# A change to a kernel

A Trainium2 kernel in Tile. Each change is traced through the code before it is run; then its result is given, and at the end why.

## The inputs

From the reference program:

~~~python
D_MODEL = 1024
BATCH = 1
SEQ = 256
DEPTH = 4
N_MIXERS = 4
HEAD_DIM = 64
RMS_EPS = 1e-6
NEG_INF = -1e30
TINY = 1e-30
Q_BLOCK = 128
A_HEADS = D_MODEL // HEAD_DIM
A_KV_HEADS = A_HEADS // 4
A_GROUP = A_HEADS // A_KV_HEADS
A_CMP_BLOCK = 32
A_CMP_STRIDE = 16
A_CMP_HIDDEN = 4 * HEAD_DIM
A_SEL_BLOCK = 64
A_SEL_TOPK = 16
A_WINDOW = 512
A_Q_BLOCK = 64
A_FORCE_BONUS = 1e3
A_SPLITS = (A_HEADS * HEAD_DIM,) + (A_KV_HEADS * HEAD_DIM,) * 6 + (3 * A_HEADS, D_MODEL)
A_IN = sum(A_SPLITS)
B_HEADS = D_MODEL // (2 * HEAD_DIM)
B_IN = 4 * D_MODEL
C_PATTERNS = ((128, 1), (512, 4), (2048, 16))
C_GROUPS = 3
C_HEADS = 4
C_V_DIM = D_MODEL // C_HEADS
C_Q_BLOCK = 64
C_IN = 2 * C_GROUPS * C_HEADS * HEAD_DIM + 2 * D_MODEL
D_HEADS = D_MODEL // HEAD_DIM
D_IN = 4 * D_MODEL
DEPTH_2 = 1
GRID_W = 64
NA_HEADS = 8
NA_HEAD_DIM = 64
NA_WIN_ROWS_MAX = 8
NA_WIN_COLS = 16
NA_WIDTH = NA_HEADS * NA_HEAD_DIM
MLA_HEADS = 8
MLA_Q_RANK = 256
MLA_KV_RANK = 128
MLA_NOPE_DIM = 64
def setup_inputs(seed=0):
    out = dict(first_inputs(seed))
    for name, value in second_inputs(seed + 1).items():
        if name != "x":
            out[name + "_2"] = value
    return out
def setup_inputs(seed=0):
    import zlib
    import numpy as np
    out = dict(_drawn_inputs(seed))
    spreads = {}
    factors = {'a_cmp_pos_k': 3.764,
     'b_lambda': 3.749,
     'b_sub_gain': 3.378,
     'b_ada_2': 4.562,
     'g_norm1_2': 8.0,
     'w_in_2': 3.036,
     'g_na_q_2': 8.0,
     'g_na_k_2': 8.0,
     'na_rpb_2': 8.0,
     'g_q_lat_2': 8.0,
     'w_uq_2': 8.0,
     'g_kv_lat_2': 8.0,
     'w_ukv_2': 4.933,
     'g_mla_q_2': 8.0,
     'g_mla_k_2': 8.0,
     'w_proj_na_2': 4.07,
     'w_proj_mla_2': 4.943,
     'w_out_2': 3.256,
     'g_norm2_2': 32.714,
     'e_bias_2': 12.843}
    for name, (base, spread) in spreads.items():
        noise = np.random.default_rng([zlib.crc32(name.encode()), seed]).standard_normal(out[name].shape)
        drawn = base * np.exp(spread * noise) if base else spread * noise
        out[name] = jnp.asarray(drawn.astype(out[name].dtype))
    for name, factor in factors.items():
        out[name] = (out[name] * factor).astype(out[name].dtype)
    return out
~~~

## The kernel

This version passes the check below. Parts that the changes do not touch are left out, as marked.

~~~python
import math
from contextlib import ExitStack
import numpy as np
import concourse.bass as bass
import concourse.tile as tile
from concourse import mybir
from concourse._compat import with_exitstack
F32 = mybir.dt.float32
F32R = mybir.dt.float32r
I32 = mybir.dt.int32
BF16 = mybir.dt.bfloat16
AF = mybir.ActivationFunctionType
OP = mybir.AluOpType
AX = mybir.AxisListType
PSUM = bass.MemoryType.PSUM
P = 128
S = 256
D = 1024
KT = D // P
# ... lines 20 to 22 left out
E = 64
LAM_INIT = 0.8 - 0.6 * math.exp(-0.3)
EXP_SET = "natural_log_exp_and_others"
def cols_chunk(w, cols, k0=0, nk=8):
    c = w[k0 * P:(k0 + nk) * P][:, cols]
    return c.reshape(nk, P, c.shape[1]).transpose(1, 0, 2).reshape(P, -1)
def rng(a, n):
    return np.arange(a, a + n)
def chunk_table():
    t = []
    def add(name, key, cols, k0=0, nk=8):
        t.append((name, key, np.asarray(cols), k0, nk))
    def w_out(key, n):
        for half in range(2):
# ... lines 37 to 54 left out
    for key, okey in (("b_w_in", "b_w_out"), ("c_w_in", "c_w_out"), ("d_w_in", "d_w_out")):
# ... lines 56 to 77 left out
    for k0 in (0, 4):
# ... lines 79 to 81 left out
    for i in range(2):
        add("ukv", "w_ukv_2", rng(512 * i, 512), 0, 1)
    for i in range(2):
        add("pna", "w_proj_na_2", rng(512 * i, 512), 0, 4)
# ... lines 86 to 93 stand in the diff
    for c in t:
        r.append(c)
        if c[1][0] in "bcd" and ada and c[0] in "kvz":
# ... lines 97 to 118 stand in the diff
    x["w_exp"] = np.concatenate([eg.reshape(E, P, 2048), eu.reshape(E, P, 2048), ed.reshape(E, P, 2048)], axis=2)
    x["x"] = g["x"].reshape(2, P, D)
    x["pos"] = np.ascontiguousarray(g["positions_2"].reshape(2, P).T)
    def col(a):
        return a.reshape(-1, P).T
    x["cols"] = np.concatenate([
# ... lines 125 to 132 left out
        col(g["g_q_lat_2"].reshape(-1)),
        col(g["g_kv_lat_2"].reshape(-1)),
        np.tile(g["g_mla_q_2"].reshape(-1), 2)[:P].reshape(P, 1),
        np.tile(g["g_mla_k_2"].reshape(-1), 2)[:P].reshape(P, 1),
# ... lines 137 to 143 stand in the diff
    x["w2v"] = cols_chunk(wkey("a_cmp_w2_v", g), rng(0, 64), 0, 2)
    rq, cq = np.divmod(np.arange(P), 64)
    j = np.arange(-2, 4)
    ck = np.arange(64)
# ... lines 148 to 153 left out
def constants():
# ... lines 155 to 168 left out
        t.append(np.where((dc >= 0) & (n < 15), dc, big))
    t.append(np.where(p >= 31, 1.0, 0.0))
    cs = np.clip(np.arange(P) % 64 - 8, 0, 48)[:, None]
    ck = np.arange(64)[None, :]
# ... lines 173 to 178 stand in the diff
    return [float(np.float32(2.0 ** (-8.0 * (i + 1) / n))) for i in range(n)]
def pi_parts():
    parts, r = [], 2 * math.pi
    for _ in range(4):
# ... lines 183 to 187 left out
class Kernel:
    NHL = 3
    NRAW = 2
    def __init__(self, ctx, tc, ins, out, stop=None):
        self.ctx, self.tc, self.nc = ctx, tc, tc.nc
        self.ins, self.out, self.stop = ins, out, stop
        nc = self.nc
        self.const = ctx.enter_context(tc.tile_pool(name="const", bufs=1))
        self.keep = ctx.enter_context(tc.tile_pool(name="keep", bufs=1))
# ... lines 197 to 202 stand in the diff
    def acc(self):
        return self.bank("acc", 2)
    def copy(self, out, in_, eng=None):
        if eng is None:
            self.flip ^= 1
            eng = "av"[self.flip]
        if eng == "a":
            self.nc.scalar.activation(out, in_, AF.Copy)
        else:
            self.nc.vector.tensor_copy(out, in_)
    def split(self, hi, lo, src):
        self.nc.scalar.activation(hi, src, AF.Copy)
        self.nc.vector.tensor_tensor(lo, src, hi.bitcast(F32), OP.subtract)
    def rstd(self, ss, n, scale, tag):
        nc = self.nc
        v = self.sm.tile([P, 3 * n], F32, tag="rs" + tag, name="rs" + tag)
        v, r, t = v[:, :n], v[:, n:2 * n], v[:, 2 * n:3 * n]
        nc.vector.tensor_scalar(v, ss, scale, EPS, op0=OP.mult, op1=OP.add)
        nc.scalar.activation(r, v, AF.Ln)
        nc.scalar.activation(r, r, AF.Exp, scale=-0.5)
        nc.vector.tensor_mul(t, r, r)
        nc.vector.tensor_mul(t, t, v)
        nc.vector.tensor_scalar(t, t, -0.5, 1.5, op0=OP.mult, op1=OP.add)
        nc.vector.tensor_mul(t, r, t)
        return t
    def stream_init(self):
# ... lines 229 to 239 stand in the diff
            return
# ... lines 241 to 251 stand in the diff
    def stream_split(self):
        i = self.n_split
        if i >= len(CHUNKS):
            return
        name, _, cols, k0, nk = CHUNKS[i]
        n = nk * len(cols)
        raw = self.raw.pop(i)
# ... lines 259 to 262 left out
        else:
            hi = self.wp.tile([P, self.CH], F32R, tag="hi", name=f"hi{i}", bufs=self.NHL)
            lo = self.wp.tile([P, self.CH], F32R, tag="lo", name=f"lo{i}", bufs=self.NHL)
# ... lines 266 to 268 left out
    def get(self, name):
        while CHUNKS[self.n_get][0] == "ada":
            self.n_get += 1
        i = self.n_get
        assert CHUNKS[i][0] == name, (CHUNKS[i][0], name)
        while len(self.hl) < self.NHL - 1 and self.n_split < len(CHUNKS):
            self.stream_split()
        self.n_get += 1
        return self.hl.pop(i)
    def ada(self, c0, k0, w):
        nc = self.nc
        for k in range(4):
            sc = self.sc[:, k0 + k:k0 + k + 1]
            if k0 + k == 0:
                self.macc = self.modp.tile([P, 512], F32, tag="macc", name="macc", bufs=1)
                nc.vector.tensor_scalar(self.macc, w[:, k, :], sc, None, op0=OP.mult)
            else:
                nc.vector.scalar_tensor_tensor(self.macc, w[:, k, :], sc, self.macc, op0=OP.mult, op1=OP.add)
        if k0 == 0:
# ... lines 288 to 299 stand in the diff
            cs = slice(c0 // P, c0 // P + 4)
            nc.vector.tensor_tensor(self.mcol[:, cs], b[:, 0:4], self.bada_col[:, cs], OP.add)
    def proj_t(self, name, x, evac, nct=2):
        hi, lo = self.get(name)
        nk = hi.shape[1]
        for c0 in range(0, hi.shape[2] // P, 2):
            a = self.acc()
            av = a.rearrange("p (i t) -> p i t", i=2)
# ... lines 308 to 316 left out
    def proj_n(self, names, x, evac):
        a, k0 = [], 0
        for nn, name in enumerate(names):
            hi, lo = self.get(name)
            nk, n = hi.shape[1], hi.shape[2]
            for tt in range(2):
                if nn == 0:
                    a.append(self.acc())
                for k in range(nk):
                    for j, (w, u) in enumerate(((hi, 0), (hi, 1), (lo, 0))):
                        self.nc.tensor.matmul(a[tt][:, :n], x[u][:, k0 + k, tt * P:(tt + 1) * P], w[:, k, :],
                                              start=(nn == 0 and k == 0 and j == 0),
                                              stop=(nn == len(names) - 1 and k == nk - 1 and j == 2))
                    yield 3 * (n / 2.4 + 3)
                if nn == len(names) - 1:
                    evac(tt, a[tt][:, :n])
            k0 += nk
    def drain(self, *gens):
        for g in gens:
            for _ in g:
                pass
# ... lines 338 to 347 left out
        for _ in bg:
# ... lines 349 to 359 left out
    def pre_norm(self, layer):
# ... lines 361 to 364 left out
        for tt in range(2):
            ss = self.sm.tile([P, 1], F32, tag="ss", name="ss")
            sq = self.rowp.tile([P, D], BF16, tag="sq", name="sq", bufs=1)
# ... lines 368 to 372 left out
    def u_tiles(self):
        self.x = [self.keep.tile([P, KT, S], F32R, tag=f"x{i}", name=f"x{i}") for i in range(2)]
    def transpose_u(self, tt, u):
        for j in range(2):
            b = self.bank("t", 2)
            for k in range(4):
                self.nc.tensor.transpose(b[:, k * P:(k + 1) * P], u[:, (4 * j + k) * P:(4 * j + k + 1) * P], self.ident)
            d = lambda t: t[:, 4 * j:4 * j + 4, tt * P:(tt + 1) * P]
            self.split(d(self.x[0]), d(self.x[1]), b.rearrange("p (k t) -> p k t", k=4))
    def out_proj(self, gt, rms):
        def half(hf):
# ... lines 384 to 387 left out
    def post_norm_evac(self, layer):
# ... lines 389 to 392 left out
        def evac(tt, hf, a):
            if hf == 0:
                st[tt] = (self.rowp.tile([P, 512], F32, tag="y0", name="y0", bufs=2),
                          self.sm.tile([P, 2], F32, tag="ss2", name="ss2"))
            y0, ss = st[tt]
            sq = self.rowp.tile([P, D], BF16, tag="sq", name="sq", bufs=1)
# ... lines 399 to 402 left out
            s = self.sm.tile([P, 1], F32, tag="ss", name="ss")
# ... lines 404 to 411 left out
    def late_pools(self):
        self.gp = self.scope.enter_context(self.tc.tile_pool(name="gp", bufs=1))
        self.lp2 = self.lp
        self.ap_ = self.scope.enter_context(self.tc.tile_pool(name="ap", bufs=1))
    def gt_tiles(self):
        return [self.gp.tile([P, KT, S], F32R, tag=f"g{i}", name=f"g{i}") for i in range(2)]
    def neg_bias(self, src, slope, n=S):
# ... lines 419 to 429 left out
    def setup(self):
        nc, ins = self.nc, self.ins
# ... lines 432 to 435 left out
        def take(w):
            nonlocal o
            o += w
            return cst[:, o - w:o]
        self.ident = take(P)
        self.dist = take(S)
        self.pat = [take(S) for _ in range(3)]
        self.tri = take(P)
        self.neg1 = take(P)
        self.cdist = [take(16) for _ in range(2)]
# ... lines 446 to 451 stand in the diff
        o = 0
        def tk(w):
            nonlocal o
            o += w
            return col[:, o - w:o]
        self.c_col, self.bada_col, self.g1_col, self.g2_col = tk(8), tk(48), tk(8), tk(8)
# ... lines 458 to 461 left out
        self.ones = self.const.tile([P, P], F32, name="ones")
        nc.gpsimd.memset(self.ones, 1.0)
        self.sc = self.const.tile([P, 8], F32, name="sc")
# ... lines 465 to 468 left out
        for _ in range(self.NRAW):
            self.stream_dma()
    def layer_a(self):
# ... lines 472 to 480 left out
        ctx = ExitStack()
# ... lines 482 to 486 left out
        def compress(i, nm, pos):
            xt = cp.tile([P, 4, S], F32, tag="xt", name="xt")
            def evac(c0, a):
                for ct in range(2):
                    for b in range(2):
                        h = 2 * ct + b
                        src = a[b * 64:(b + 1) * 64, ct, :]
                        nc.scalar.activation(xt[0:64, h, :], src, AF.Copy)
                        nc.vector.tensor_copy(xt[64:128, h, 0:S - 1], src[:, 1:S])
            self.drain(self.proj_t(nm, self.x, evac))
            blk = cp.tile([P, 16, 60], F32, tag="blk", name="blk")
            for h in range(4):
                s0 = xt[:, h, :]
                src = bass.AP(tensor=s0.tensor, offset=s0.offset, ap=[s0.ap[0], [2, 16], [16, 15]])
# ... lines 501 to 506 left out
        def hidden(i, nm, both):
            a = self.acc()
            for half in range(2):
                hi, lo = self.get(nm)
# ... lines 511 to 518 left out
        bv = compress(1, "vc", self.posv)
        hidden(0, "w1k", bk)
        hidden(1, "w1v", bv)
        def evac_k(br):
            def f(c0, a):
                for ct in range(2):
                    for b in range(2):
                        g = 2 * ct + b
                        src = a[b * 64:(b + 1) * 64, ct, :]
# ... lines 528 to 530 left out
        self.drain(self.proj_t("ks", self.x, evac_k(0)), self.proj_t("kw", self.x, evac_k(1)))
# ... lines 532 to 536 left out
        self.drain(self.proj_n(["vs"], self.x, evac_v(0)), self.proj_n(["vw"], self.x, evac_v(1)))
# ... lines 538 to 551 left out
        src = a[:64, 0:60].rearrange("p (g n) -> p g n", g=4)
# ... lines 553 to 565 left out
        self.drain(*[self.proj_t("z", self.x, evac_z(i)) for i in range(4)])
# ... lines 567 to 626 left out
            pt = self.ap_.tile([P, 2, 2, 4, P], F32, tag="pt", name="pt", bufs=1)
# ... lines 628 to 657 left out
        self.drain(self.proj_t("q", self.x, evac_q(0)))
        y0, y1 = self.out_proj(gt, self.post_norm_evac(0))
        bg = self.chain(*[self.proj_t("q", self.x, evac_q(g)) for g in range(1, 4)])
        for g in range(4):
# ... lines 662 to 664 left out
            else:
                self.drain(fg)
        self.drain(y0, y1)
    def layer_b(self):
# ... lines 669 to 677 left out
        lt = self.lp.tile([P, 2, 64], F32, name="lt")
# ... lines 679 to 692 left out
        self.drain(*[self.proj_t("k", self.x, evac_k(i)) for i in range(4)])
        self.drain(*[self.proj_n(["v"], self.x, evac_v(i)) for i in range(4)])
        self.drain(*[self.proj_n(["z"], self.x, evac_z(i)) for i in range(4)])
        nc.scalar.preload_act_table_set(EXP_SET)
        for tt in range(2):
# ... lines 698 to 734 left out
            pt = self.ap_.tile([P, 3, P], F32, tag="pt", name="pt", bufs=2)
# ... lines 736 to 744 left out
            ob = self.ap_.tile([P, 2, P], F32, tag="ob", name="ob", bufs=2)
# ... lines 746 to 758 left out
        self.drain(self.proj_t("q", self.x, evac_q(0)))
        y0, y1 = self.out_proj(gt, self.post_norm_evac(1))
        for i in range(4):
# ... lines 762 to 764 left out
            else:
                self.drain(fg)
        self.drain(y0, y1)
    def layer_c(self):
# ... lines 769 to 774 left out
        self.drain(*[self.proj_t("k", self.x, (lambda i: lambda c0, a: self.copy(kT[:, 2 * i:2 * i + 2, :], a))(i)) for i in range(3)])
        self.drain(*[self.proj_n(["v"], self.x, (lambda i: lambda tt, a: self.copy(vn[:, tt, 256 * i:256 * i + 256], a))(i)) for i in range(4)])
        self.drain(*[self.proj_t("z", self.x, (lambda i: lambda c0, a: nc.scalar.activation(zs[:, 2 * i:2 * i + 2, :], a, AF.Silu))(i)) for i in range(4)])
# ... lines 778 to 819 left out
            pt = self.ap_.tile([P, 384], F32, tag="pt", name="pt", bufs=3)
# ... lines 821 to 833 left out
        self.drain(self.proj_t("q", self.x, evac_q(0)), self.proj_t("q", self.x, evac_q(1)))
        y0, y1 = self.out_proj(gt, self.post_norm_evac(2))
        for i in range(2):
# ... lines 837 to 839 left out
            else:
                self.drain(fg)
        self.drain(y0, y1)
    def layer_d(self):
# ... lines 844 to 847 left out
        self.drain(*[self.proj_t("k", self.x, (lambda i: lambda c0, a: self.copy(kT[:, 2 * i:2 * i + 2, :], a))(i)) for i in range(4)])
        self.drain(*[self.proj_n(["v"], self.x, (lambda i: lambda tt, a: self.copy(vn[:, tt, 256 * i:256 * i + 256], a))(i)) for i in range(4)])
        self.drain(*[self.proj_t("z", self.x, (lambda i: lambda c0, a: nc.scalar.activation(zs[:, 2 * i:2 * i + 2, :], a, AF.Silu))(i)) for i in range(4)])
# ... lines 851 to 898 left out
        self.drain(self.proj_t("q", self.x, evac_q(0)))
        y0, y1 = self.out_proj(gt, self.post_norm_evac(3))
        for i in range(4):
# ... lines 902 to 904 left out
            else:
                self.drain(fg)
        self.drain(y0, y1)
# ... lines 908 to 931 left out
        half = self.const.tile([P, 1], F32, name="half")
# ... lines 933 to 935 left out
        nc.scalar.activation(self.cos, n, AF.Sin, scale=-1.0, bias=half)
    def mod_norm(self, gain, i):
        nc = self.nc
        shift = self.mcol[:, 24 * i:24 * i + 8]
        g = self.sm.tile([P, 8], F32, tag="mg", name="mg")
        nc.vector.scalar_tensor_tensor(g, self.mcol[:, 24 * i + 8:24 * i + 16], 1.0, gain, op0=OP.add, op1=OP.mult)
        self.u_tiles()
        for tt in range(2):
            ss = self.sm.tile([P, 1], F32, tag="ss", name="ss")
            sq = self.rowp.tile([P, D], BF16, tag="sq", name="sq", bufs=1)
            nc.scalar.activation(sq, self.h[:, tt, :], AF.Square, accum_out=ss)
            r = self.rstd(ss, 1, 1.0 / D, "p")
            u = self.rowp.tile([P, D], F32, tag="scr", name="scr", bufs=1)
            nc.vector.tensor_scalar(u, self.h[:, tt, :], r, None, op0=OP.mult)
            for j in range(2):
                b = self.bank("t", 2)
                f = self.rowp.tile([P, 4, P], F32, tag="mf", name="mf", bufs=2)
                for k in range(4):
                    kk = 4 * j + k
                    nc.tensor.transpose(b[:, k * P:(k + 1) * P], u[:, kk * P:(kk + 1) * P], self.ident)
                for k in range(4):
                    kk = 4 * j + k
                    nc.vector.tensor_scalar(f[:, k], b[:, k * P:(k + 1) * P], g[:, kk:kk + 1], shift[:, kk:kk + 1],
                                            op0=OP.mult, op1=OP.add)
                d = lambda t: t[:, 4 * j:4 * j + 4, tt * P:(tt + 1) * P]
                self.split(d(self.x[0]), d(self.x[1]), f)
    def head_norm(self, x, n, dim, tag):
        nc = self.nc
        sq = self.ap_.tile([P, n, dim], F32, tag="hsq", name="hsq", bufs=1)
        nc.scalar.activation(sq, x, AF.Square)
        ss = self.sm.tile([P, n], F32, tag="hss" + tag, name="hss")
# ... lines 967 to 973 left out
        x1, x2 = x[:, :, 0:16], x[:, :, 16:32]
# ... lines 975 to 981 left out
    def block_2(self):
        nc = self.nc
        self.mod_norm(self.g1_col, 0)
        sg = self.lp.tile([P, 16, S], F32, name="sg")
        yn = [self.lp.tile([P, 4, S], F32R, name=f"yn{i}") for i in range(2)]
        ym = [self.lp.tile([P, 4, S], F32R, name=f"ym{i}") for i in range(2)]
        scope = ExitStack()
        self.lp2 = scope.enter_context(self.tc.tile_pool(name="na", bufs=1))
        self.ap_ = scope.enter_context(self.tc.tile_pool(name="nap", bufs=1))
# ... lines 991 to 999 left out
        self.drain(*[self.proj_t("gate", self.x, evac_g(i)) for i in range(8)])
# ... lines 1001 to 1015 left out
        for i in range(2):
            self.drain(self.proj_n(["nq"], self.x, evac_qk(i, qT, qg[:, 0:1])))
        for i in range(2):
            self.drain(self.proj_n(["nk"], self.x, evac_qk(i, kT, self.gnak)))
        for i in range(2):
            self.drain(self.proj_n(["nv"], self.x, (lambda i: lambda tt, a: self.copy(vn[:, tt, 256 * i:256 * i + 256], a))(i)))
# ... lines 1022 to 1038 left out
            pt = self.ap_.tile([P, 2, S], F32, tag="pt", name="pt", bufs=2)
# ... lines 1040 to 1059 left out
        self.drain(self.pipeline([n1, n2, n3], list(range(8)), cost))
        scope.close()
        scope = ExitStack()
        self.lp2 = scope.enter_context(self.tc.tile_pool(name="mla", bufs=1))
        mq = self.lp2.tile([96, 8, S], F32, name="mq")
        mk = self.lp2.tile([96, 8, S], F32, name="mk")
        vm = self.lp2.tile([P, 2, 512], F32, name="vm")
        lat_scope = ExitStack()
        self.ap_ = lat_scope.enter_context(self.tc.tile_pool(name="latp", bufs=1))
# ... lines 1069 to 1107 left out
        def evac_ukv(i):
            def f(tt, a):
                t = self.ap_.tile([P, 4, 96], F32, tag="mn", name="mn", bufs=2)
                av = a.rearrange("p (h d) -> p h d", h=4)
# ... lines 1112 to 1135 left out
        self.drain(lat())
        lat_scope.close()
        self.ap_ = scope.enter_context(self.tc.tile_pool(name="mlap", bufs=1))
# ... lines 1139 to 1145 left out
        def evac_pmla(i):
            def f(c0, a):
                c = 4 * i + c0
                t = self.ap_.tile([P, 2, S], F32, tag="mt", name="mt", bufs=2)
                nc.vector.tensor_tensor(t, a, sg[:, 8 + c:10 + c, :], OP.mult)
                nc.vector.tensor_tensor(t, t, sg[:, c:c + 2, :], OP.add)
                self.split(gt[0][:, c:c + 2, :], gt[1][:, c:c + 2, :], t)
            return f
# ... lines 1154 to 1185 stand in the diff
            nc.vector.match_replace(gm[:, tt], g8[:, tt], gs[:, tt], mk)
        nc.vector.tensor_scalar(gm, gm, mk, None, op0=OP.is_equal)
        gb = gm.rearrange("p t g -> p (t g)")[:, :, None].to_broadcast([P, 16, 8])
        sv = sel.rearrange("p t (g e) -> p (t g) e", g=8)
        nc.vector.tensor_tensor(sv, sv, gb, OP.mult)
        nc.vector.tensor_scalar(gm, gm, 1.0, BIG, op0=OP.subtract, op1=OP.mult)
        nc.vector.tensor_tensor(sv, sv, gb, OP.add)
# ... lines 1193 to 1259 stand in the diff
        tc = self.tc
        self.ctx.enter_context(tc.manual_schedule())
        self.setup()
        layers = [self.layer_a, self.layer_b, self.layer_c, self.layer_d, self.block_2, self.moe]
        self.nc.scalar.preload_act_table_set(EXP_SET)
# ... lines 1265 to 1273 stand in the diff
                self.scope = s
                if i < 4:
                    self.pre_norm(i)
# ... lines 1277 to 1279 left out
def tile_kernel(ctx, tc, ins, out, stop=None):
    Kernel(ctx, tc, ins, out, stop).run()
def kernel(**inputs):
# ... lines 1283 to 1286 left out
    ins = {k: nc.dram_tensor(f"in_{k}_dram", a.shape, mybir.dt.from_np(a.dtype), kind="ExternalInput").ap()
# ... lines 1288 to 1293 left out
~~~

## The check

Each version is built for the chip and then run in the instruction-level simulator with its race detector on. The run must end, and the outputs must be finite and agree with the reference within bounds. A version can fail by a data race, a semaphore race, a deadlock, NaN or inf, wrong values, a read of memory that it has not written, or a refusal by the build. The simulator fills memory that was never written with NaN and refuses most reads of bytes that still belong to an earlier tile. Tile gives a tile its slot at its first write; tiles of one tag take their slots in the order in which the code first writes them, while other ready work may be reordered; a deadlock over slots is found when the kernel is built. The race detector takes semaphore waits and drains, with what follows from them, as order. Queue order serves between TensorE's matmuls and transposes, except in the row-tile case below; on another engine it does not order a compute instruction's write after an earlier compute instruction's read, whatever the distance. It also counts as data races, when nothing orders them, two engines on one PSUM bank and 32-partition quadrant, reads included; two matmuls from different row tiles of one tiling mode into one bank and quadrant; and two Pool instructions in which different Q7 cores both read or both write the same 16 partitions, the cores being counted from each operand's start partition. A wait on an engine's compute instruction covers its earlier compute instructions. Most reads of SBUF or PSUM bytes last written under another tensor's name are refused, padding included.

## Change 1, to the kernel above

~~~diff
--- before.py
+++ after.py
@@ -86,8 +86,9 @@
     for i in range(2):
         add("pmla", "w_proj_mla_2", rng(512 * i, 512), 0, 4)
     w_out("w_out_2", 8)
-    add("rg", "shared", rng(0, 288))
-    add("gu", "shared", rng(288, 288))
+    add("router", "w_router_2", np.concatenate([rng(0, 64), rng(0, 64)]))
+    add("sg", "w_sh_gate_2", rng(0, 256))
+    add("su", "w_sh_up_2", rng(0, 256))
     add("sd", "w_sh_down_2", rng(0, D), 0, 2)
     ada = [("ada", "w_ada_2", rng(512 * (i // 2), 512), 4 * (i % 2), 4) for i in range(24)]
     r = []
@@ -97,22 +98,16 @@
             r.append(ada.pop(0))
     assert not ada
     t = r
-    for ex in range(E):
-        add("eg", "exp", rng(0, 256), ex, 8)
-        add("eu", "exp", rng(0, 256), ex, 8)
-        add("ed", "exp", rng(0, D), ex, 2)
     return t
 CHUNKS = chunk_table()
 def wkey(key, inputs):
-    if key == "shared":
-        return np.concatenate([wkey(k, inputs) for k in ("w_router_2", "w_sh_gate_2", "w_sh_up_2")], axis=1)
     a = inputs[key]
     return a.reshape(a.shape[-2], a.shape[-1])
 def lay_out(inputs):
     x = {}
     g = {k: np.asarray(v) for k, v in inputs.items()}
     x["w_all"] = np.concatenate(
-        [cols_chunk(wkey(key, g), cols, k0, nk).ravel() for _, key, cols, k0, nk in CHUNKS if key != "exp"])
+        [cols_chunk(wkey(key, g), cols, k0, nk).ravel() for _, key, cols, k0, nk in CHUNKS])
     eg = g["w_exp_gate_2"][0].reshape(E, 8, P, 256).transpose(0, 2, 1, 3)
     eu = g["w_exp_up_2"][0].reshape(E, 8, P, 256).transpose(0, 2, 1, 3)
     ed = g["w_exp_down_2"][0].reshape(E, 2, P, D).transpose(0, 2, 1, 3)
@@ -137,7 +132,7 @@
     ], axis=1)
     x["rows"] = np.concatenate([
         g["norm_pre"], g["norm_post"],
-        g["b_ada_2"].reshape(6, D)[[2, 5]],
+        g["b_ada_2"].reshape(6, D)[2:6], g["g_norm2_2"],
     ], axis=0)
     x["small"] = np.concatenate([g["b_lambda"].reshape(-1), g["b_sub_gain"].reshape(-1), g["e_bias_2"].reshape(-1)])
     x["w2k"] = cols_chunk(wkey("a_cmp_w2_k", g), rng(0, 64), 0, 2)
@@ -173,6 +168,14 @@
     t.append(np.where((ck >= cs) & (ck < cs + 16), 0.0, BIG))
     inv = (np.float32(10000.0) ** (-np.arange(16, dtype=np.float32) / np.float32(16))).astype(np.float32)
     t.append(np.tile(inv[None], (P, 1)))
+    t.append(np.where(q[:, None] < q[None, :], 1.0, 0.0))
+    e = np.arange(P) % E
+    t.append(np.tile(63.0 - np.arange(E)[None], (P, 1)))
+    t.append((63.0 - e)[:, None])
+    half = np.arange(P)[:, None] // E == np.arange(P)[None, :] // E
+    t.append(np.where(half, np.arange(P)[None, :] % E, -1.0))
+    t.append(np.where(p < E, p, 0))
+    t.append(np.tile(np.arange(P)[None] - 999.0, (P, 1)))
     c["consts"] = np.concatenate(t, axis=1).astype(np.float32)
     return c
 def slopes(n):
@@ -197,6 +200,7 @@
         self.wp = ctx.enter_context(tc.tile_pool(name="wp", bufs=1))
         self.sm = ctx.enter_context(tc.tile_pool(name="sm", bufs=2))
         self.ps = ctx.enter_context(tc.tile_pool(name="ps", bufs=1, space=PSUM))
+        self.dram = ctx.enter_context(tc.tile_pool(name="dram", bufs=1, space=bass.MemoryType.DRAM))
         self.flip = 0
     def bank(self, tag, bufs, parts=P, name=None):
         return self.ps.tile([P, 512], F32, tag=tag, name=name or tag, bufs=bufs)
@@ -229,11 +233,10 @@
         self.offs, o = [], 0
         for _, key, cols, _, nk in CHUNKS:
             self.offs.append(o)
-            if key != "exp":
-                o += P * nk * len(cols)
+            o += P * nk * len(cols)
         self.n_dma = self.n_split = self.n_get = 0
         self.raw, self.hl = {}, {}
-        self.CH = 2304
+        self.CH = 2240
     def stream_dma(self):
         i = self.n_dma
         if i >= len(CHUNKS):
@@ -241,11 +244,7 @@
         name, key, cols, k0, nk = CHUNKS[i]
         n = nk * len(cols)
         t = self.wp.tile([P, self.CH], F32, tag="raw", name=f"raw{i}", bufs=self.NRAW)
-        if key == "exp":
-            j = ("eg", "eu", "ed").index(name)
-            src = self.ins["w_exp"][k0, :, 2048 * j:2048 * (j + 1)]
-        else:
-            src = self.ins["w_all"][self.offs[i]:self.offs[i] + P * n].rearrange("(p n) -> p n", p=P)
+        src = self.ins["w_all"][self.offs[i]:self.offs[i] + P * n].rearrange("(p n) -> p n", p=P)
         self.nc.sync.dma_start(t[:, :n], src)
         self.raw[i] = t
         self.n_dma += 1
@@ -288,12 +287,12 @@
             return
         part, c = divmod(c0, D)
         b = self.bank("t", 2)
-        if part in (2, 5):
-            i = (2, 5).index(part)
-            nc.tensor.matmul(b, self.ones, self.macc, start=True, stop=True)
-            r = self.modp.tile([P, 512], F32, tag="brow", name="brow", bufs=1)
-            nc.gpsimd.dma_start(r, self.ins["rows"][8 + i:9 + i, c:c + 512].to_broadcast([P, 512]))
-            nc.vector.tensor_tensor(self.grow[:, i, c:c + 512], b, r, OP.add)
+        if part >= 2:
+            nc.tensor.matmul(b[0:1, :], self.ones[:, 0:1], self.macc, start=True, stop=True)
+            r = self.modp.tile([1, 512], F32, tag="brow", name="brow", bufs=1)
+            nc.scalar.dma_start(r, self.ins["rows"][6 + part:7 + part, c:c + 512])
+            nc.vector.tensor_tensor(r, b[0:1, :], r, OP.add)
+            nc.scalar.dma_start(self.mrow[part - 2:part - 1, c:c + 512], r)
         else:
             for j in range(4):
                 nc.tensor.matmul(b[:, j:j + 1], self.macc[:, j * P:(j + 1) * P], self.ones[:, 0:1], start=True, stop=True)
@@ -446,6 +445,12 @@
         self.rowok = take(1)
         self.na_mask = take(64)
         self.inv_freq = take(16)
+        self.before = take(P)
+        self.erow = take(E)
+        self.ecol = take(1)
+        self.slot = take(P)
+        self.enum = take(1)
+        self.iota = take(P)
         nn = ins["cols"].shape[1]
         col = self.const.tile([P, nn], F32, name="col")
         nc.scalar.dma_start(col, ins["cols"])
@@ -1154,32 +1159,34 @@
         self.weave(self.pipeline([m1, n2, m3], list(range(8)), cost),
                    self.chain(*[self.proj_t("pna", yn, evac_pna(i)) for i in range(2)]), 0.5)
         self.drain(*[self.proj_t("pmla", ym, evac_pmla(i)) for i in range(2)])
+        g1 = self.ap_.tile([P, D], F32, name="g1")
+        nc.scalar.dma_start(g1, self.mrow[0:1, :].to_broadcast([P, D]))
         def evac_y(tt, hf, a):
             c = slice(512 * hf, 512 * hf + 512)
             t = self.ap_.tile([P, 512], F32, tag="yt", name="yt", bufs=2)
-            nc.vector.tensor_tensor(t, a, self.grow[:, 0, c], OP.mult)
+            nc.vector.tensor_tensor(t, a, g1[:, c], OP.mult)
             nc.vector.tensor_tensor(self.h[:, tt, c], self.h[:, tt, c], t, OP.add)
         self.drain(*self.out_proj(gt, evac_y))
         scope.close()
     def route(self, lg):
-        nc = self.nc
-        eb = self.lp.tile([P, E], F32, name="eb")
+        nc, lp = self.nc, self.rp
+        eb = lp.tile([P, E], F32, name="eb")
         nc.gpsimd.dma_start(eb, self.ins["small"][384:448].rearrange("(o n) -> o n", o=1).to_broadcast([P, E]))
-        sc = self.lp.tile([P, 2, E], F32, name="scores")
-        sel = self.lp.tile([P, 2, E], F32, name="sel")
+        sc = lp.tile([P, 2, E], F32, name="scores")
+        sel = lp.tile([P, 2, E], F32, name="sel")
         nc.scalar.activation(sc, lg, AF.Sigmoid)
         nc.vector.tensor_tensor(sel, sc, eb[:, None, :].to_broadcast([P, 2, E]), OP.add)
-        top = self.lp.tile([P, 2, 8, 8], F32, name="top")
+        top = lp.tile([P, 2, 8, 8], F32, name="top")
         for tt in range(2):
             for g in range(8):
                 nc.vector.max(top[:, tt, g, :], sel[:, tt, 8 * g:8 * g + 8])
-        gs = self.lp.tile([P, 2, 8], F32, name="gs")
+        gs = lp.tile([P, 2, 8], F32, name="gs")
         nc.vector.tensor_tensor(gs, top[:, :, :, 0], top[:, :, :, 1], OP.add)
         mk = 3.0e38
-        g8 = self.lp.tile([P, 2, 8], F32, name="g8")
-        gm = self.lp.tile([P, 2, 8], F32, name="gm")
-        t8 = self.lp.tile([P, 2, 8], F32, name="t8")
-        em = self.lp.tile([P, 2, E], F32, name="em")
+        g8 = lp.tile([P, 2, 8], F32, name="g8")
+        gm = lp.tile([P, 2, 8], F32, name="gm")
+        t8 = lp.tile([P, 2, 8], F32, name="t8")
+        em = lp.tile([P, 2, E], F32, name="em")
         for tt in range(2):
             nc.vector.max(g8[:, tt], gs[:, tt])
             nc.vector.memset(g8[:, tt, 4:8], -mk)
@@ -1193,67 +1200,288 @@
         for tt in range(2):
             nc.vector.max(t8[:, tt], sel[:, tt])
             nc.vector.match_replace(em[:, tt], t8[:, tt], sel[:, tt], mk)
-        nc.vector.tensor_scalar(em, em, mk, None, op0=OP.is_equal)
-        nc.vector.tensor_tensor(em, em, sc, OP.mult)
-        s = self.lp.tile([P, 2], F32, name="gsum")
+        m = lp.tile([P, 2, P], BF16, name="mask")
+        for i in range(2):
+            nc.vector.tensor_scalar(m[:, :, i * E:(i + 1) * E], em, mk, None, op0=OP.is_equal)
+        b = self.tbank()
+        ob, tri = self.ones_b, self.tri_b
+        nc.tensor.matmul(b[:, 0:E], tri, m[:, 0, 0:E], start=True, stop=True)
+        nc.tensor.matmul(b[:, E:2 * E], ob, m[:, 0, 0:E], start=True, stop=False)
+        nc.tensor.matmul(b[:, E:2 * E], tri, m[:, 1, 0:E], start=False, stop=True)
+        for tt in range(2):
+            nc.tensor.matmul(b[:, 2 * E:3 * E], ob, m[:, tt, 0:E], start=(tt == 0), stop=(tt == 1))
+        for tt in range(2):
+            nc.tensor.matmul(b[:, 3 * E:3 * E + 2], m[:, tt, :], ob[:, 0:2], start=(tt == 0), stop=(tt == 1))
+        cnt = b[:, 2 * E:3 * E]
+        key = lp.tile([P, E], F32, name="key")
+        kc = lp.tile([P, 1], F32, name="kc")
+        nc.vector.scalar_tensor_tensor(key, cnt, 64.0, self.erow, op0=OP.mult, op1=OP.add)
+        nc.vector.scalar_tensor_tensor(kc, b[:, 3 * E:3 * E + 1], 64.0, self.ecol, op0=OP.mult, op1=OP.add)
+        junk = lp.tile([P, E], F32, name="junk")
+        rank = lp.tile([P, 1], F32, name="rank")
+        nc.vector.tensor_scalar(junk, key, kc, 0.0, op0=OP.is_gt, op1=OP.add, accum_out=rank)
+        perm = lp.tile([P, P], F32, name="perm")
+        nc.vector.tensor_scalar(perm, self.slot, rank, None, op0=OP.is_equal)
+        numf = lp.tile([1, 2], F32, name="numf")
+        for i, lim in enumerate((0.0, 128.0)):
+            nc.vector.tensor_scalar(junk[0:1], cnt[0:1], lim, 0.0, op0=OP.is_gt, op1=OP.add, accum_out=numf[:, i:i + 1])
+        num = self.mp.tile([1, 2], I32, name="num")
+        nc.vector.tensor_copy(num, numf)
+        e = self.tbank()
+        nc.tensor.matmul(e[0:1, 0:E], self.enum, perm[:, 0:E], start=True, stop=True)
+        self.eid = self.mp.tile([1, E], I32, name="eid")
+        nc.vector.tensor_copy(self.eid, e[0:1, 0:E])
+        pg = lp.tile([P, 2, 2, E], F32, name="pg")
+        mf = m[:, :, 0:E]
+        pv = b[:, 0:2 * E].rearrange("p (t e) -> p t e", t=2)
+        nc.vector.scalar_tensor_tensor(pg[:, :, 0], pv, 999.0, mf, op0=OP.subtract, op1=OP.mult)
+        nc.vector.tensor_tensor(em, mf, sc, OP.mult)
+        s = lp.tile([P, 2], F32, name="gsum")
         nc.vector.tensor_reduce(s, em, AX.X, OP.add)
         nc.vector.reciprocal(s, s)
         for tt in range(2):
-            nc.vector.tensor_scalar(em[:, tt], em[:, tt], s[:, tt:tt + 1], 2.5, op0=OP.mult, op1=OP.mult)
-        return em
+            nc.vector.tensor_scalar(pg[:, tt, 1], em[:, tt], s[:, tt:tt + 1], 2.5, op0=OP.mult, op1=OP.mult)
+        b = self.tbank()
+        for tt in range(2):
+            nc.tensor.transpose(b[:, tt * P:(tt + 1) * P], pg[:, tt].rearrange("p a e -> p (a e)"), self.ident)
+        pgt = lp.tile([P, 2, P], F32, name="pgt")
+        nc.vector.tensor_copy(pgt, b[:, :S].rearrange("p (t q) -> p t q", t=2))
+        b = self.tbank()
+        for tt in range(2):
+            nc.tensor.matmul(b[:, tt * P:(tt + 1) * P], pgt[:, tt], perm, start=True, stop=True)
+        bv = b[:, :S].rearrange("p (t a e) -> p t a e", t=2, a=2)
+        self.place = self.mp.tile([P, 2, E], F32, name="place")
+        self.gsp = self.mp.tile([P, 2, E, 2], F32R, name="gsp")
+        nc.vector.tensor_copy(self.place, bv[:, :, 0])
+        self.split(self.gsp[:, :, :, 0], self.gsp[:, :, :, 1], bv[:, :, 1])
+        return num
+    def tbank(self):
+        self.ti ^= 1
+        return self.tb[self.ti]
+    def abank(self):
+        self.ai ^= 1
+        return self.ab[self.ai]
+    def norm_2(self):
+        nc = self.nc
+        p = self.rp
+        g = p.tile([P, D], F32, name="g2")
+        sh = p.tile([P, D], F32, name="sh2")
+        gr = p.tile([P, D], F32, name="g2r")
+        nc.scalar.dma_start(g, self.mrow[2:3, :].to_broadcast([P, D]))
+        nc.scalar.dma_start(sh, self.mrow[1:2, :].to_broadcast([P, D]))
+        nc.scalar.dma_start(gr, self.ins["rows"][12:13, :].to_broadcast([P, D]))
+        nc.vector.scalar_tensor_tensor(g, g, 1.0, gr, op0=OP.add, op1=OP.mult)
+        self.u_tiles()
+        us = []
+        for tt in range(2):
+            ss = self.sm.tile([P, 1], F32, tag="ss", name="ss")
+            sq = p.tile([P, D], BF16, tag="sq", name="sq", bufs=1)
+            nc.scalar.activation(sq, self.h[:, tt, :], AF.Square, accum_out=ss)
+            r = self.rstd(ss, 1, 1.0 / D, "p")
+            u = p.tile([P, D], F32, tag="u", name="u", bufs=2)
+            nc.vector.scalar_tensor_tensor(u, self.h[:, tt, :], r, g, op0=OP.mult, op1=OP.mult)
+            nc.vector.tensor_tensor(u, u, sh, OP.add)
+            self.transpose_u(tt, u)
+            us.append(u)
+        return us
     def moe(self):
-        nc = self.nc
-        self.mod_norm(self.g2_col, 1)
-        self.late_pools()
-        lg = self.lp.tile([P, 2, E], F32, name="lg")
-        sgt = self.lp.tile([P, 2, 256], F32, name="sgt")
-        sa = self.lp.tile([P, 2, 256], F32, name="sa")
-        def evac_rg(tt, a):
-            nc.vector.tensor_copy(lg[:, tt], a[:, 0:64])
-            nc.scalar.activation(sgt[:, tt, 0:224], a[:, 64:288], AF.Silu)
-        def evac_gu(tt, a):
-            nc.scalar.activation(sgt[:, tt, 224:256], a[:, 0:32], AF.Silu)
-            nc.vector.tensor_tensor(sa[:, tt], a[:, 32:288], sgt[:, tt], OP.mult)
-        self.drain(self.proj_n(["rg"], self.x, evac_rg), self.proj_n(["gu"], self.x, evac_gu))
-        gates = self.route(lg)
+        nc, tc = self.nc, self.tc
+        self.mp = self.scope.enter_context(tc.tile_pool(name="mp", bufs=1))
+        tri_b = self.tri_b = self.mp.tile([P, P], BF16, name="tri_b")
+        self.ones_b = self.mp.tile([P, P], BF16, name="ones_b")
+        nc.gpsimd.tensor_copy(tri_b, self.before)
+        nc.gpsimd.memset(self.ones_b, 1.0)
+        self.g2row = self.mp.tile([P, D], F32, name="gate2")
+        nc.scalar.dma_start(self.g2row, self.mrow[3:4, :].to_broadcast([P, D]))
+        hn = [self.mp.tile([P, 2, D], F32R, name=f"hn{i}") for i in range(2)]
+        route_scope = ExitStack()
+        self.rp = route_scope.enter_context(tc.tile_pool(name="rp", bufs=1))
+        self.tb = [self.bank("t", 2) for _ in range(2)]
+        self.ab = [self.bank("acc", 2) for _ in range(2)]
+        self.ti = self.ai = 0
         y = [[self.bank("s", 3), self.bank("s", 3)], [self.bank("s", 3), self.bank("o", 1)]]
-        def down(a_tok, name, first, last):
-            at = [self.ap_.tile([P, 2, S], F32R, tag=f"at{i}", name=f"at{i}", bufs=2) for i in range(2)]
-            b = self.bank("t", 2)
-            bv = b.rearrange("p (f t) -> p f t", f=2)
-            for f in range(2):
-                for tt in range(2):
-                    nc.tensor.transpose(bv[:, f, tt * P:(tt + 1) * P], a_tok[:, tt, f * P:(f + 1) * P], self.ident)
-            self.split(at[0], at[1], bv)
+        us = self.norm_2()
+        def mm_t(name, n):
             hi, lo = self.get(name)
-            for tt in range(2):
-                for hf in range(2):
-                    for f in range(2):
-                        for j, (w, u) in enumerate(((hi, 0), (hi, 1), (lo, 0))):
-                            nc.tensor.matmul(y[tt][hf], at[u][:, f, tt * P:(tt + 1) * P], w[:, f, 512 * hf:512 * hf + 512],
-                                             start=(first and f == 0 and j == 0), stop=(last and f == 1 and j == 2))
-        down(sa, "sd", True, False)
-        for ex in range(E):
-            ba = [self.acc() for _ in range(2)]
-            for c, name in enumerate(("eg", "eu")):
-                hi, lo = self.get(name)
-                for tt in range(2):
-                    for k in range(8):
-                        for j, (w, u) in enumerate(((hi, 0), (hi, 1), (lo, 0))):
-                            nc.tensor.matmul(ba[tt][:, 256 * c:256 * c + 256], self.x[u][:, k, tt * P:(tt + 1) * P], w[:, k, :],
-                                             start=(k == 0 and j == 0), stop=(k == 7 and j == 2))
-            sv = self.ap_.tile([P, 2, 256], F32, tag="esv", name="esv", bufs=2)
-            a = self.ap_.tile([P, 2, 256], F32, tag="ea", name="ea", bufs=2)
-            for tt in range(2):
-                nc.scalar.activation(sv[:, tt], ba[tt][:, 0:256], AF.Silu)
-                nc.vector.scalar_tensor_tensor(a[:, tt], ba[tt][:, 256:512], gates[:, tt, ex:ex + 1], sv[:, tt], op0=OP.mult, op1=OP.mult)
-            down(a, "ed", False, ex == E - 1)
+            a = self.abank()
+            for i in range(n):
+                for k in range(KT):
+                    for j, (w, u) in enumerate(((hi, 0), (hi, 1), (lo, 0))):
+                        nc.tensor.matmul(a[:, i * S:(i + 1) * S], w[:, k, i * P:(i + 1) * P], self.x[u][:, k, :],
+                                         start=(k == 0 and j == 0), stop=(k == KT - 1 and j == 2))
+            return a
+        a = mm_t("router", 1)
+        lt = self.rp.tile([64, S], F32, name="lt")
+        nc.vector.tensor_copy(lt, a[:64, :S])
+        b = self.tbank()
+        for tt in range(2):
+            nc.tensor.transpose(b[:, tt * E:(tt + 1) * E], lt[:, tt * P:(tt + 1) * P], self.ident[:64, :64])
+        num = self.route(b[:, :2 * E].rearrange("p (t e) -> p t e", t=2))
+        for tt in range(2):
+            self.split(hn[0][:, tt], hn[1][:, tt], us[tt])
+        sgt = self.rp.tile([P, 2, S], F32, name="sgt")
+        sa = self.rp.tile([P, 2, S], F32, name="sa")
+        at = [self.rp.tile([P, 2, S], F32R, name=f"sat{i}") for i in range(2)]
+        nc.scalar.activation(sgt, mm_t("sg", 2).rearrange("p (f t) -> p f t", f=2), AF.Silu)
+        nc.vector.tensor_tensor(sa, mm_t("su", 2).rearrange("p (f t) -> p f t", f=2), sgt, OP.mult)
+        self.split(at[0], at[1], sa)
+        hi, lo = self.get("sd")
+        for tt in range(2):
+            for hf in range(2):
+                for f in range(2):
+                    for j, (w, u) in enumerate(((hi, 0), (hi, 1), (lo, 0))):
+                        nc.tensor.matmul(y[tt][hf], at[u][:, f, tt * P:(tt + 1) * P], w[:, f, 512 * hf:512 * hf + 512],
+                                         start=(f == 0 and j == 0), stop=False, skip_group_check=True)
+        route_scope.close()
+        self.units(num, hn, y)
         for tt in range(2):
             for hf in range(2):
                 c = slice(512 * hf, 512 * hf + 512)
-                t = self.ap_.tile([P, 512], F32, tag="yt", name="yt", bufs=2)
-                nc.vector.tensor_tensor(t, y[tt][hf], self.grow[:, 1, c], OP.mult)
+                t = self.mp.tile([P, 512], F32, tag="yt", name="yt", bufs=1)
+                nc.vector.tensor_tensor(t, y[tt][hf], self.g2row[:, c], OP.mult)
                 nc.vector.tensor_tensor(self.h[:, tt, c], self.h[:, tt, c], t, OP.add)
+    def units(self, num, hn, y):
+        nc, tc = self.nc, self.tc
+        mp = self.scope.enter_context(tc.tile_pool(name="up", bufs=1))
+        NR, NW = 4, 4
+        raw = [self.wp.tile([P, self.CH], F32, tag="raw", name=f"eraw{i}", bufs=self.NRAW) for i in range(self.NRAW)]
+        raw += [mp.tile([P, 2048], F32, name=f"eraw{i}") for i in range(self.NRAW, NR)]
+        hl = [[self.wp.tile([P, self.CH], F32R, tag=t, name=f"e{t}{i}", bufs=self.NHL) for i in range(self.NHL)] +
+              [mp.tile([P, 2048], F32R, name=f"e{t}{i}") for i in range(self.NHL, NW)] for t in ("hi", "lo")]
+        self.u_tiles()
+        xg = [self.x, [mp.tile([P, KT, S], F32R, name=f"xg{i}") for i in range(2)]]
+        pm = [mp.tile([P, 2, S], F32R, name=f"pm{i}") for i in range(1)]
+        pt = [mp.tile([P, S], F32R, name=f"pt{i}") for i in range(4)]
+        gc = [mp.tile([P, 1], F32, name=f"gc{i}") for i in range(4)]
+        sv = mp.tile([P, 256], F32, name="sv")
+        av = mp.tile([P, 256], F32, name="av")
+        at = [mp.tile([P, 2, P], F32R, name=f"at{i}") for i in range(2)]
+        yo = [[mp.tile([P, D], F32R, name=f"yo{j}{i}") for i in range(2)] for j in range(1)]
+        second = ([mp.tile([P, 2, P], F32R, name="pm2")], mp.tile([P, S], F32R, name="pt2"), mp.tile([P, 1], F32, name="gc2"))
+        n_act = nc.values_load(num[0:1, 0:1], min_val=8, max_val=E, skip_runtime_bounds_check_because="every token has eight experts")
+        n_two = nc.values_load(num[0:1, 1:2], min_val=0, max_val=15, skip_runtime_bounds_check_because="2048 places in all")
+        def load(u):
+            e = nc.sync.value_load(self.eid[0:1, u:u + 1], min_val=0, max_val=E - 1)
+            for j in range(3):
+                nc.sync.dma_start(raw[(3 * u + j) % NR][:, :2048],
+                                  self.ins["w_exp"][bass.ds(e, 1), :, 2048 * j:2048 * (j + 1)].rearrange("o p n -> p (o n)"))
+        def cut(u, j):
+            i = 3 * u + j
+            r, hi, lo = raw[i % NR][:, :2048], hl[0][i % NW][:, :2048], hl[1][i % NW][:, :2048]
+            nc.scalar.activation(hi, r, AF.Copy)
+            eng = nc.gpsimd if j == 2 else nc.vector
+            eng.tensor_tensor(lo, r, hi.bitcast(F32), OP.subtract)
+        def w(u, j, nk):
+            i = (3 * u + j) % NW
+            return [hl[q][i][:, :2048].rearrange("p (k c) -> p k c", k=nk) for q in range(2)]
+        def places(u, pmv, ptv, gcv, shift):
+            for tt in range(2):
+                nc.vector.tensor_scalar(pmv[:, tt, :], self.iota, self.place[:, tt, u:u + 1], -float(shift), op0=OP.subtract, op1=OP.is_equal)
+            b = self.tbank()
+            for tt in range(2):
+                nc.tensor.transpose(b[:, tt * P:(tt + 1) * P], pmv[:, tt, :].bitcast(F32), self.ident)
+            for tt in range(2):
+                nc.tensor.matmul(b[:, S:S + 2], pmv[:, tt, :], self.gsp[:, tt, u, :], start=(tt == 0), stop=(tt == 1))
+            nc.vector.tensor_copy(ptv, b[:, :S])
+            nc.vector.tensor_reduce(gcv, b[:, S:S + 2], AX.X, OP.add)
+        def gather(pmv, dst, n):
+            per = 512 // n
+            for k0 in range(0, KT, per):
+                for part in range(2):
+                    b = self.tbank()
+                    for k in range(per):
+                        for tt in range(2):
+                            nc.tensor.matmul(b[:, k * n:(k + 1) * n], hn[part][:, tt, (k0 + k) * P:(k0 + k + 1) * P], pmv[:, tt, :],
+                                             start=(tt == 0), stop=(tt == 1))
+                    self.copy(dst[part][:, k0:k0 + per, :n], b.rearrange("p (k n) -> p k n", k=per), "av"[part])
+        def front(u):
+            load(u)
+            cut(u, 0)
+            if u % 2 == 0:
+                for i in range(2):
+                    if u + i < E:
+                        places(u + i, pm[0][:, :, i * P:(i + 1) * P], pt[(u + i) % 4], gc[(u + i) % 4], 0)
+        def gate_up(u, xv):
+            a = self.abank()
+            g, up = w(u, 0, 8), w(u, 1, 8)
+            for c, ww in enumerate((g, up)):
+                for k in range(KT):
+                    for j, (q, p) in enumerate(((0, 0), (0, 1), (1, 0))):
+                        nc.tensor.matmul(a[:, c * 256:(c + 1) * 256], xv[p][:, k, :], ww[q][:, k, :],
+                                         start=(k == 0 and j == 0), stop=(k == KT - 1 and j == 2))
+            return a
+        def act(a):
+            nc.scalar.activation(sv, a[:, 0:256], AF.Silu)
+            nc.vector.tensor_tensor(av, a[:, 256:512], sv, OP.mult)
+        def turn():
+            b = self.tbank()
+            for f in range(2):
+                nc.tensor.transpose(b[:, f * P:(f + 1) * P], av[:, f * P:(f + 1) * P], self.ident)
+            self.split(at[0], at[1], b[:, :S].rearrange("p (f t) -> p f t", f=2))
+        def down(u, gcv):
+            d = w(u, 2, 2)
+            for hf in range(2):
+                a = self.abank()
+                c = slice(512 * hf, 512 * hf + 512)
+                for f in range(2):
+                    for j, (q, p) in enumerate(((0, 0), (0, 1), (1, 0))):
+                        nc.tensor.matmul(a, at[p][:, f, :], d[q][:, f, c], start=(f == 0 and j == 0), stop=(f == 1 and j == 2))
+                nc.scalar.activation(yo[0][0][:, c], a, AF.Copy, scale=gcv)
+                nc.vector.scalar_tensor_tensor(yo[0][1][:, c], a, gcv, yo[0][0][:, c].bitcast(F32), op0=OP.mult, op1=OP.subtract)
+        def combine(ptv):
+            for hf in range(2):
+                for tt in range(2):
+                    for p in range(2):
+                        nc.tensor.matmul(y[tt][hf], ptv[:, tt * P:(tt + 1) * P], yo[0][p][:, 512 * hf:512 * hf + 512],
+                                         start=False, stop=False, skip_group_check=True)
+        def xs(u):
+            return [t[:, :, (u % 2) * P:(u % 2 + 1) * P] for t in xg[(u // 2) % 2]]
+        def back(u, nxt=None):
+            a = gate_up(u, xs(u))
+            act(a)
+            if nxt is not None:
+                cut(nxt, 1)
+            if nxt is not None and nxt % 2 == 0:
+                gather(pm[0], xg[(nxt // 2) % 2], S)
+            turn()
+            if nxt is not None:
+                cut(nxt, 2)
+            if u:
+                combine(pt[(u - 1) % 4])
+            down(u, gc[u % 4])
+            if u < 15:
+                with tc.If(n_two > u):
+                    combine(pt[u % 4])
+                    again(u)
+        def again(u):
+            pm2, pt2, gc2 = second
+            places(u, pm2[0], pt2, gc2, 128)
+            x2 = [t[:, :, (u % 2) * P:(u % 2 + 1) * P] for t in xg[(u // 2) % 2]]
+            gather(pm2[0], x2, P)
+            act(gate_up(u, x2))
+            turn()
+            down(u, gc2)
+            nc.vector.tensor_copy(pt[u % 4], pt2)
+        def region(u):
+            front(u)
+            if u == 0:
+                gather(pm[0], xg[0], S)
+                cut(0, 1)
+                cut(0, 2)
+            else:
+                back(u - 1, u)
+            if u + 1 == E:
+                back(u)
+                combine(pt[u % 4])
+            elif u + 1 < 8:
+                region(u + 1)
+            else:
+                with tc.If(n_act > u + 1) as c:
+                    region(u + 1)
+                with c.Else():
+                    back(u)
+                    combine(pt[u % 4])
+        region(0)
     def finish(self):
         self.nc.sync.dma_start(self.out.rearrange("b (t p) d -> p (b t) d", p=P), self.h)
     def run(self):
@@ -1265,9 +1493,12 @@
         for i, f in enumerate(layers):
             if self.stop is not None and i >= self.stop:
                 break
+            if i == 4:
+                mod_scope.close()
             if i == 1:
-                self.modp = self.ctx.enter_context(tc.tile_pool(name="modp", bufs=1))
-                self.grow = self.modp.tile([P, 2, D], F32, name="grow")
+                mod_scope = ExitStack()
+                self.modp = mod_scope.enter_context(tc.tile_pool(name="modp", bufs=1))
+                self.mrow = self.dram.tile([4, D], F32, name="mrow")
             with ExitStack() as s:
                 self.rowp = s.enter_context(tc.tile_pool(name="rowp", bufs=1))
                 self.lp = s.enter_context(tc.tile_pool(name="lp", bufs=1))
~~~

### Trace

1. The diff, hunk by hunk.
 - Chunk table: `rg`/`gu` become `router` (128 columns), `sg` and `su` (256 each). The expert chunks leave the stream.
 - `rows` gains b_ada parts 2..5 at rows 8..11 and `g_norm2_2` at row 12.
 - Constants: `before`, `erow`, `ecol`, `slot`, `enum`, `iota`.
 - A DRAM pool appears, and `CH` goes from 2304 to 2240.
 - `ada`: parts 2..5 go to the DRAM tile `mrow` [4, D].
 - `evac_y` reads `g1`, loaded from `mrow`.
 - `route`: adds mask, counts, rank, permutation, `place` and `gsp`, using banks `tb`.
 - `moe`/`units`: experts in order of count, gathered tokens, a ring of 4 raw and 4 hi/lo weight slots, nested `tc.If`.
 - `run`: `modp` closes before layer 4.

2. Constants. The appended widths are 128, 64, 1, 128, 1, 128, and the takes are P, E, 1, P, 1, P in the same order. `take` and the table agree.

3. `mrow`. Part 2 reads `rows[8:9]` and part 5 reads `rows[11:12]`. The writes go to rows 0..3: gate 1, shift 2, scale 2, gate 2. Row 0 goes to `g1`, row 1 to `sh`, row 2 to `g` (plus 1.0, times row 12), row 3 to `g2row`. The indices agree. `mrow` is a tile, so the DMA reads carry dependencies on the DMA writes; the Trainium skill's DMA page says one queue alone would not order them.

4. Stream width. `router` fills 8*128 = 1024 columns, `sg` and `su` 2048, `sd` 2*1024 = 2048. All fit 2240. Some older chunk widths are in lines left out.

5. Banks in `route`. Does a later `start` lose an open sum? The group on `b[:, E:2*E]` is ones on token tile 0, then tri on tile 1, with nothing between. The count group and the `3*E` group also finish before the next opens. The Trainium skill's PSUM page says `first_mm` clears bits over the whole bank, not data, so finished columns remain. With `ti` = 0, the logits take `tb[1]`, the counts `tb[0]`, `e` takes `tb[1]` after the logits are consumed, the transposes take `tb[0]` after `pg`, and the permuted result `tb[1]`. Closed.

6. Banks of `y`. Four tiles, three of tag `s` and one of `o`, each a full bank. The shared expert opens each with `start=(f == 0 and j == 0)` and no later matmul into them has `start`, so every `combine` adds. Closed.

7. Ranking. `key` = 64*count + 63 - e is distinct per expert, so `rank` counts larger keys and `perm` is one-hot in each half. Rank 0 has the largest count. `numf` holds the number of experts with count above 0 and above 128. Since 2048/129 is 15.9, at most 15 can exceed 128, matching `max_val=15` and `u < 15`.

8. Places. `place` is pos-999 for a chosen token, 0 otherwise. `iota` minus it gives n-pos, compared with -shift. Pos 5, shift 0 gives n = 5; pos 130, shift 128 gives n = 2. An unchosen token gives n-999, at most -872, never 0 or -128. `pm[0]` has both halves written at even u, and E = 64 is even.

9. Raw ring, NR = 4. `load(u)` writes slots 3u, 3u+1, 3u+2 mod 4. For u = 1 these are 3, 0, 1; slots 0 and 1 held gate 0 and up 0, both cut in `region(0)`. For u = 10 they are 2, 3, 0; the older contents were cut by `back(8, 9)`. Every raw slot is cut before being reloaded.

10. Weight ring, NW = 4, normal path. Unit u holds gate in 3u, up in 3u+1, down in 3u+2 mod 4. For u = 0 these are 0, 1, 2. `front(1)` cuts gate 1 into slot 3. In `back(0, 1)`, `gate_up(0)` reads slots 0 and 1; then `cut(1, 1)` writes 4 mod 4 = slot 0 and `cut(1, 2)` writes 5 mod 4 = slot 1; then `down(0)` reads slot 2. The first pass of each unit is right.

11. Is the second pass given the same weights? After `down`, the code runs `with tc.If(n_two > u): combine(pt[u % 4])` and `again(u)`. `again` calls `gate_up(u, x2)`, whose `w(u, 0, 8), w(u, 1, 8)` name slots 0 and 1 again for u = 0. By step 10 these now hold up 1 and down 1. Middle trip u = 7: its slots are 1, 2, 3; `cut(8, 1)` writes 25 mod 4 = 1 and `cut(8, 2)` writes 26 mod 4 = 2. Last trip u = 14: slots 2, 3, 0; `cut(15, 1)` writes 46 mod 4 = 2 and `cut(15, 2)` writes 47 mod 4 = 3. The general identity is 3(u+1)+1 = 3u+4. Nothing in `again` cuts or loads afresh. Only the down weights survive. So whenever `nxt` exists, the overflow tokens are multiplied by the next expert's up matrix as gate and its down matrix as up: finite, initialised bytes, and wrong. Tile orders these accesses faithfully, so no race follows.

12. Does the run take that branch? It needs an expert with more than 128 of 256 tokens; the mean is 2048/64 = 32. `e_bias_2` is scaled by 12.843 and `g_norm2_2` by 32.714, and the shift row is common to all tokens, so popularity is likely skewed. The base draws are not printed, so the branch is likely rather than proved.

13. Other buffers of the second pass. `again` rewrites one half of `xg` for u only, leaving the other half, which for even u is that of u+1. It writes `yo` after the first `combine`, then copies `pt2` into `pt[u % 4]`, so the deferred `combine` adds the second places once. These are right.

14. Engines and names. `cut` uses Pool on SBUF only; PSUM is read by Vector and Scalar. `tb` and `ab` are created before `norm_2` but first written after its banks, so slots can turn over. The `eraw` and `ehi` tiles of pool `wp` follow consumed stream tiles. The complete SBUF total cannot be formed from the printed lines.

15. Forecast. The one fault found is step 11: the second pass reads weight slots already refilled for the next expert, certain if any count passes 128. With skewed routing expected, finite wrong values are the likeliest result. If no expert passes 128, the version should pass, the riskiest access then being the reuse in step 10, closed by `gate_up` preceding `cut(nxt, 1)`.

Verdict before the run: it gives wrong values (chance of passing: 40 in 100).

### Result

The version deadlocked.

~~~text
DeadlockException: Deadlock detected!
Tile pt2_9826 (needed by I-10161, InstTensorCopy from kernel.py::1385) is waiting for a slot of tag 'pt2' (without tag= or offset=, a tile's tag is its name) of pool 'up' (bufs=1); all of that tag's slots are held by pt2_9839.
If the tiles on a line above must be live at the same time, raise bufs= for their tag or give some of them another tag.
  line 1521, in kernel: with tile.TileContext(nc) as tc:
~~~

## Trying a fix

`pt` names four tiles `pt0` to `pt3`; `second` names another `pt2`, in the same pool `up` with `bufs=1`. A name serves as tag, so both share one slot. Counting tile calls from 9826 (`pt[2]`) reaches `second[1]` at 9839. `again(0)` first writes 9839 in `region(1)`; `front(2)` then copies into 9826, while 9839 stays needed through `again(14)`. Change 1 added both names. `gc2` collides likewise, next in `places`. Both tiles of each pair are live together, so separate names are needed; renaming `second` touches one line. The freed block would still compute wrongly, as step 11 recounts, so `cut(nxt, 1)` and `cut(nxt, 2)` must follow `again(u)`; raw contents remain until the next `front`.

~~~diff
--- before.py
+++ after.py
@@ -1358,5 +1358,5 @@
         at = [mp.tile([P, 2, P], F32R, name=f"at{i}") for i in range(2)]
         yo = [[mp.tile([P, D], F32R, name=f"yo{j}{i}") for i in range(2)] for j in range(1)]
-        second = ([mp.tile([P, 2, P], F32R, name="pm2")], mp.tile([P, S], F32R, name="pt2"), mp.tile([P, 1], F32, name="gc2"))
+        second = ([mp.tile([P, 2, P], F32R, name="pm2")], mp.tile([P, S], F32R, name="ptb"), mp.tile([P, 1], F32, name="gcb"))
         n_act = nc.values_load(num[0:1, 0:1], min_val=8, max_val=E, skip_runtime_bounds_check_because="every token has eight experts")
         n_two = nc.values_load(num[0:1, 1:2], min_val=0, max_val=15, skip_runtime_bounds_check_because="2048 places in all")
@@ -1440,11 +1440,7 @@
             a = gate_up(u, xs(u))
             act(a)
-            if nxt is not None:
-                cut(nxt, 1)
             if nxt is not None and nxt % 2 == 0:
                 gather(pm[0], xg[(nxt // 2) % 2], S)
             turn()
-            if nxt is not None:
-                cut(nxt, 2)
             if u:
                 combine(pt[(u - 1) % 4])
@@ -1454,4 +1450,7 @@
                     combine(pt[u % 4])
                     again(u)
+            if nxt is not None:
+                cut(nxt, 1)
+                cut(nxt, 2)
         def again(u):
             pm2, pt2, gc2 = second
~~~

The second places and gates get slots of their own, so neither first write waits for a tile still needed. The later cuts keep slots 3u and 3u+1 intact through `again(u)` and still precede `gate_up(u + 1)`. The pool grows by 1024 bytes per partition for `ptb`, plus a small padded tile for `gcb`; the total space rests on left-out lines. Nested branches not yet run may hide another fault, so passing is somewhat likelier than not. Chance of passing: 57 in 100.

The patched version passed the check.

The run confirms that the patch cures the deadlock for the check. The moved cuts were not tested alone, no result shows the branch being taken, and nothing ran on a chip. "separate names are needed" is too strong: another tag or `bufs=2` would serve. "must follow `again(u)`" holds only for its `gate_up`. The cuts lose their early place even at u >= 15, where no second pass exists.

## Why change 1 failed

The deciding rule stands in the message: without `tag=` or `offset=`, a tile's tag is its name, and the tiles of one tag share the slots that `bufs` gives. Before the change the expert loop had no pool `up`, and its `at`, `esv` and `ea` tiles carried explicit tags with `bufs=2`. `pm2` collides with nothing, since `pm` holds only `pm0`.

On a chip. The build stops while the instructions are being ordered, so no program exists and nothing reaches a chip.

On a chip. The build stops while the instructions are being ordered, so no program exists and nothing reaches a chip.

The trace in hindsight. Step 14 was incomplete: it considered slots only for `tb`, `ab`, `eraw` and `ehi` and did not compare the names within pool `up`. Step 13 followed `pt2` into `pt[u % 4]` as though they were separate buffers, so its "These are right" was false. Writing out `f"pt{i}"` for i = 0..3 beside `name="pt2"` would have shown the shared tag.

Step 15 ranked a fault that depends on routing first, and its statement that the version should pass if no expert passes 128 was false. The deadlock depends on no data, because the bodies of `tc.If` are traced at build.

Step 11's arithmetic holds on recount, but its consequence in the failing version was not run. In the patched version both cuts follow `again(u)`, so slots 3u and 3u+1 mod 4 still hold unit u's gate and up weights when the second pass reads them.

Step 9's conclusion holds, though for u = 10 only slot 0, with up 9, was cut inside `back(8, 9)`: slot 2 held down 8, cut in `back(7, 8)`, and slot 3 held gate 9, cut in `front(9)`.

To carry over. When a change adds tiles without `tag=` or `offset=` to a pool, expand every f-string name and compare it with the other names and tags of that pool. A tile's default tag is its name, and the build can deadlock when more tiles of one tag must be live together than `bufs` gives slots.
